# A change to a kernel

A Trainium2 kernel in raw Bass. Each change is traced through the code before it is run; then its result is given, and at the end why.

## The inputs

From the reference program:

~~~python
D_MODEL = 1024
BATCH = 1
SEQ = 1024
DEPTH = 2
CHUNK = 64
Q_BLOCK = 128
RMS_EPS = 1e-6
N_BUCKETS = 32
MAX_DISTANCE = 128
A_HEADS = 4
A_HEAD_DIM = 64
A_V_DIM = 2 * A_HEAD_DIM
A_WIDTH = A_HEADS * A_V_DIM
B_HEADS = 8
B_HEAD_DIM = 64
B_WIDTH = B_HEADS * B_HEAD_DIM
IDX_HEADS = 8
IDX_DIM = 64
TOPK_MAX = 256
BIAS_HEADS = A_HEADS + B_HEADS
L0_WIDTH = A_WIDTH + B_WIDTH
L0_SIZES = (A_HEADS * 2 * A_HEAD_DIM, A_HEADS * 2 * A_HEAD_DIM, A_WIDTH,
            B_WIDTH, B_HEAD_DIM, B_HEAD_DIM,
            IDX_HEADS * IDX_DIM, IDX_DIM, IDX_HEADS,
            L0_WIDTH)
L0_COLS = sum(L0_SIZES)
C_HEADS = 16
C_NOPE = 64
C_ROPE = 32
C_V = 64
Q_LORA = 384
KV_LORA = 256
C_WIDTH = C_HEADS * C_V
ROPE_THETA = 10000.0
L1_SIZES = (Q_LORA, KV_LORA, C_ROPE, C_WIDTH)
L1_COLS = sum(L1_SIZES)
N_EVEN = (DEPTH + 1) // 2
N_ODD = DEPTH // 2
DEPTH_2 = 1
HEAD_DIM = 64
MIX_WIDTH = D_MODEL
ATTN_WIDTH = MIX_WIDTH // 2
FOURIER_WIDTH = MIX_WIDTH - ATTN_WIDTH
Q_PER_KV = 4
def setup_inputs(seed=0):
    out = dict(first_inputs(seed))
    for name, value in second_inputs(seed + 1).items():
        if name != "x":
            out[name + "_2"] = value
    return out
def setup_inputs(seed=0):
    import zlib
    import numpy as np
    out = dict(_drawn_inputs(seed))
    spreads = {}
    factors = {'e_norm': 3.543,
     'e_lam_k1': 5.14,
     'e_lam_q2': 5.408,
     'e_subln': 7.591,
     'o_norm': 8.0,
     'o_q_norm': 8.0,
     'o_kv_norm': 8.0,
     'final_norm': 2.769,
     'rel_bias_2': 4.604,
     'b_ada_2': 3.554,
     'norm_mix_g_2': 8.0,
     'norm_ffn_g_2': 8.0,
     'b_fourier_2': 8.0,
     'q_norm_g_2': 8.0,
     'k_norm_g_2': 8.0,
     'sink_2': 8.0}
    for name, (base, spread) in spreads.items():
        noise = np.random.default_rng([zlib.crc32(name.encode()), seed]).standard_normal(out[name].shape)
        drawn = base * np.exp(spread * noise) if base else spread * noise
        out[name] = __import__('jax').numpy.asarray(drawn.astype(out[name].dtype))
    for name, factor in factors.items():
        out[name] = (out[name] * factor).astype(out[name].dtype)
    return out
~~~

## The kernel

This version passes the check below. Parts that the changes do not touch are left out, as marked.

~~~python
import math
from contextlib import ExitStack
import numpy as np
import concourse.bass as bass
from concourse import mybir
F32 = mybir.dt.float32
F32R = mybir.dt.float32r
I32 = mybir.dt.int32
U32 = mybir.dt.uint32
BF16 = mybir.dt.bfloat16
ALU = mybir.AluOpType
ACT = mybir.ActivationFunctionType
AX = mybir.AxisListType
P = 128
SEQ = 1024
D = 1024
NB = SEQ // P
# ... lines 18 to 29 left out
W_HEADS, W_KV, W_DIM = 8, 2, 64
EXPERTS, CAP, FF = 16, 128, 1024
REL_LEN, REL_ZERO = 512, 255
class Core:
    def __init__(self, nc, ctx):
        self.nc, self.ctx = nc, ctx
        self.scope = ctx
        self.taken = []
    def sb(self, name, shape, dtype=F32):
        return self.scope.enter_context(self.nc.sbuf_tensor(name, shape, dtype))
    def sem(self, name):
        self.taken.append(self.nc.alloc_semaphore(name=name))
        return self.taken[-1]
# ... lines 43 to 52 left out
class Chain:
    def __init__(self, core, name):
        self.sem, self.n, self.eng = core.sem(name), 0, None
    def note(self, ins):
        self.n += 1
        ins.then_inc(self.sem, 1)
    def wait(self):
        self.eng.wait_ge(self.sem, self.n)
    def __call__(self, ins):
        self.note(ins)
# ... lines 63 to 68 stand in the diff
        self.tab1 = k.sb("tab1", [32, 12])
        self.tab2 = k.sb("tab2", [32, 8])
        self.far = k.sb("tab_far", [12, 1])
        self.lamd = k.sb("lamd", [P, 4])
# ... lines 73 to 75 left out
    def load(self, e):
        a, in_ = self.a, self.in_
        e.dma_start(self.t.ident[:], a["c_ident"]).then_inc(in_, 16)
# ... lines 79 to 86 left out
        nc, ps = self.nc, self.t.ps
# ... lines 88 to 90 left out
    def dve_rows(self, e):
        nc, link, ps, rows_ = self.nc, self.link, self.t.ps, self.t.bias_rows
        link.eng = e
        e.wait_ge(self.pe_, 2)
        link(nc.vector.tensor_copy(self.far[:], ps[0:12, 4, 0:1]))
        nc.vector.tensor_scalar(rows_[0:12, :], ps[0:12, 4, :], self.far[:], 8.0, ALU.subtract, ALU.mult).then_inc(self.ready, 1)
# ... lines 97 to 115 left out
    def __init__(self, k, tag, t, src, gain, hT, ndim=D, keep=None, banks=range(4), xbuf=None, junk=None):
        self.nc, self.t, self.src, self.gain, self.hT, self.ndim = k.nc, t, src, gain, hT, ndim
        self.keep, self.banks = keep, banks
        self.kc = ndim // P
        per = min(4, self.kc)
# ... lines 121 to 159 left out
        for _ in self.dve_steps(e):
# ... lines 161 to 191 left out
class SummedNorm:
    BANKS, NG = 4, 2
    def __init__(self, k, tag, t, src, gain, split, whole, xbuf, last, early, mod=None, twice=False, gain_ahead=None):
        self.early, self.ahead = early, gain_ahead
        self.nc, self.t, self.src, self.gain, self.split, self.whole = k.nc, t, src, gain, split, whole
# ... lines 197 to 202 left out
        self.g_in, self.eps_set, self.sums = k.sem(f"{tag}_gin"), k.sem(f"{tag}_eps"), k.sem(f"{tag}_sums")
# ... lines 204 to 219 left out
    def act_roots(self, e):
        e.wait_ge(self.eps_set, 1)
        self.nc.scalar.activation(self.warm[:], self.eps[:], ACT.Sqrt)
        for i in range(2 if self.twice else 1):
            e.wait_ge(self.sums, i + 1)
            self.nc.scalar.activation(self.stat[:, 0, :], self.stat[:, 2, :] if i else self.t.sums[:, 0, 0:NB], ACT.Sqrt,
                                      bias=self.eps[:], scale=1.0 / D).then_inc(self.root, 1)
    def dve_roots(self, e):
# ... lines 228 to 234 left out
        V.tensor_tensor(part(0, self.last), part(0, self.last), part(0, NB), ALU.add).then_inc(self.sums, 1)
# ... lines 236 to 238 left out
        else:
            link(V.reciprocal(first, stat[:, 0, :]))
            link(V.tensor_tensor(stat[:, 2, :], first, first, ALU.mult))
            V.tensor_tensor(stat[:, 2, :], stat[:, 2, :], second, ALU.mult).then_inc(self.sums, 1)
# ... lines 243 to 266 left out
    def dve_move(self, e, b):
        V, t, dst = self.nc.vector, self.t, self.whole[b % 2]
        for i in range(self.NG):
            g, c = b * self.NG + i, 4 * i
            bank = g % self.BANKS
# ... lines 272 to 280 left out
    def act_high(self, e, b):
        e.wait_ge(self.moved, (b + 1) * self.NG)
        self.nc.scalar.activation(self.split[0][:, :, b * P:(b + 1) * P], self.whole[b % 2], ACT.Copy).then_inc(self.highs, 1)
# ... lines 284 to 287 left out
class RowSums:
    def __init__(self, k, tag, t, junk, x=None, gain=None, gain_in=None):
        self.nc, self.t, self.junk, self.x, self.gain, self.gain_in = k.nc, t, junk, x, gain, gain_in
        self.squared, self.weighted = k.sem(f"{tag}_rows_squared"), k.sem(f"{tag}_rows_weighted")
    def square(self, out, rows, i, col):
        return self.nc.scalar.activation(out, rows, ACT.Square, accum_out=self.t.sums[:, i, col:col + 1])
    def act(self, e, at, m, i):
        y, col = at.y[m % 2][:], at.order[m]
        if self.gain is None:
            e.wait_ge(at.y_done, m + 1)
            self.square(self.junk[0], y, 0, col).then_inc(self.squared, 1)
        elif i == 0:
            e.wait_ge(self.weighted, m + 1)
            self.square(y, y, 0, col).then_inc(self.squared, 1)
        else:
            e.wait_ge(self.squared, 2 * m + 1)
            self.square(y, self.x(m), 1, col).then_inc(self.squared, 1)
    def act_half(self, e, at, i):
        m, c = NB - 1, slice(512 * i, 512 * i + 512)
        col = NB if i else at.order[m]
        if self.gain is None:
            e.wait_ge(self.squared, m)
        e.wait_ge(*at.ended(i))
        self.square(self.junk[0][:, c], at.y[m % 2][:, c], 0, col)
        if self.gain is not None:
            e.wait_ge(self.weighted, m + i + 1)
            self.square(self.junk[1][:, c], self.x(m)[:, c], 1, col)
    def dve(self, e, at, m):
        if self.gain is not None:
            e.wait_ge(self.gain_in, 16)
            e.wait_ge(at.y_done, m + 1)
            self.nc.vector.tensor_tensor(self.x(m), at.y[m % 2][:], self.gain, ALU.mult).then_inc(self.weighted, 1)
    def dve_half(self, e, at, i):
        m, c = NB - 1, slice(512 * i, 512 * i + 512)
        if self.gain is not None:
            e.wait_ge(*at.ended(i))
            self.nc.vector.tensor_tensor(self.x(m)[:, c], at.y[m % 2][:, c], self.gain[:, c], ALU.mult).then_inc(self.weighted, 1)
# ... lines 325 to 333 left out
class Projection:
# ... lines 335 to 350 left out
    def load(self, e, i):
# ... lines 352 to 354 left out
        for c, ap in self.strips[i].loads:
            e.dma_start(self.w[slot][:, :, c:c + ap.shape[1]], rows(ap)).then_inc(self.w_in[slot], 16)
    def sp(self, e, after=(), before=None):
# ... lines 358 to 385 left out
    def pe_group(self, e, i, j):
        nc, hT = self.k.nc, self.hT
        s, w, g = self.strips[i], self.w[self.slot[i]], self.turn[i, j]
        bank = self.banks[g % len(self.banks)]
# ... lines 390 to 427 left out
class FirstWeights:
    def __init__(self, k, tag, w, rooms, gain):
        self.w, self.rooms, self.came = w, rooms, k.lasting_sems(f"{tag}_first_in", 2)
        self.gain, self.gain_in = gain, k.lasting_sems(f"{tag}_gain_in", 1)[0]
    def load_gain(self, e, of):
        e.dma_start(self.gain[:], of).then_inc(self.gain_in, 16)
    def load(self, e, half):
        e.dma_start(self.rooms[half], rows(self.w)[:, half * KD // 2:(half + 1) * KD // 2, :]).then_inc(self.came[half], 16)
class SplitProjection(Projection):
# ... lines 437 to 446 left out
    def load_half(self, e, i, half):
        n, (_, ap) = self.strips[i].n, self.strips[i].loads[0]
        if i > (self.first is not None):
            e.wait_ge(self.lows, 2 * i - 1 + half)
        e.dma_start(self.raw[half][:, :, 0:n], rows(ap)[:, half * KD // 2:(half + 1) * KD // 2, :]).then_inc(self.raw_in[half], 16)
# ... lines 452 to 528 left out
    def pe_group(self, e, i, j):
        s, g, slot = self.strips[i], self.turn[i, j], self.slot[i]
        bank = self.banks[g % len(self.banks)]
# ... lines 532 to 534 left out
        for c in range(KD):
            if c % (KD // 2) == 0:
                e.wait_ge(self.lows, 2 * i + c // (KD // 2) + 1)
            if s.kind == "T":
                half, col = s.at(j)
                out, wide, tokens = self.t.ps[:, bank, :], slice(col * P, col * P + P), slice(half * 512, (half + 1) * 512)
            else:
                out, wide, tokens = self.t.ps[:, bank, 0:s.n], slice(0, s.n), slice(j * P, (j + 1) * P)
            wh, wl = self.w[slot][:, c, wide], self.low[slot][:, c, wide]
            xh, xl = (x[:, c, tokens] for x in self.norm.split)
# ... lines 545 to 568 left out
class GateTurnedSpill:
# ... lines 570 to 575 left out
    def put(self, strip):
        def put(e, at, ps):
# ... lines 578 to 582 left out
            return self.nc.scalar.nop()
# ... lines 584 to 597 left out
    def __init__(self, block, maps, values, chunk=None, joined=False, out=None, after=None):
        self.block, self.maps, self.values, self.chunk, self.joined = block, maps, values, chunk, joined
        self.out, self.after = out, after
        self.width = maps[0].width
        self.nk = self.width // P
        self.groups = [(c, min(4, self.nk - c)) for c in range(0, self.nk, 4)]
        self.sides = (0,) if joined else (0, 1)
class Turn:
    def __init__(self, n, engine, moved, slot, used):
# ... lines 607 to 617 stand in the diff
        width = max(u.width for u in pairs)
        self.p = tiles.get("p") or [sb(f"{tag}_p{i}", [P, width]) for i in range(4)]
        self.pT = [sb(f"{tag}_pT{i}", [P, 4 * P]) for i in range(4)]
        self.mixT = tiles.get("mixT") or [sb(f"{tag}_mixT{i}", [P, self.per, P]) for i in range(2)]
        self.stat = sb(f"{tag}_stat", [P, 6, 8])
        self.y = tiles.get("y") or [sb(f"{tag}_y{i}", [P, D]) for i in range(2)]
# ... lines 624 to 626 left out
        self.over = tiles.get("over") or [sb(f"{tag}_over{i}", [P, P]) for i in range(2)]
# ... lines 628 to 634 left out
        if heads:
            self.normed = sem(f"{tag}_normed")
            self.mix = [sb(f"{tag}_mix{i}", [P, heads * P]) for i in range(2)]
# ... lines 638 to 641 left out
        for u, pair in enumerate(pairs):
# ... lines 643 to 649 left out
            if heads and u % self.per == heads + 2:
# ... lines 651 to 654 left out
            if rows and u >= 2 * self.per and u % self.per == rows.TURN:
# ... lines 656 to 660 left out
            elif rows and u >= 2 * self.per and u % self.per == rows.TURN + 1:
# ... lines 662 to 672 left out
    def S(self, u, side):
        if self.pairs[u].width > 512:
            return self.t.ps[:, 2 * side:2 * side + 2, :].rearrange("p b n -> p (b n)")
        return self.t.ps[:, 2 * side + u % 2, :]
    def steps(self):
        U = len(self.pairs)
# ... lines 679 to 687 left out
    def pe_scores(self, e, *heads):
        nc = self.k.nc
        todo = []
        for u, side in heads:
# ... lines 692 to 698 left out
        for c, side, u in sorted(todo):
            pair = self.pairs[u]
# ... lines 701 to 704 left out
    def pe_turn(self, e, u, g):
        nc, pair = self.k.nc, self.pairs[u]
        c, n = pair.groups[g]
        for side in pair.sides:
# ... lines 709 to 714 left out
            for j in range(n):
                last = nc.tensor.transpose(self.t.ps[:, x.bank, j * P:(j + 1) * P],
                                           self.p[2 * (u % 2) + side][:, (c + j) * P:(c + j + 1) * P], self.t.ident[:])
            last.then_inc(self.turned, 1)
    def pe_sum(self, e, u):
        nc, pair = self.k.nc, self.pairs[u]
        if u:
            e.wait_ge(self.mixed, u)
        if self.aside:
            self.aside(e, u)
        if not pair.joined:
            e.wait_ge(self.inverse, self.inverse_by[u])
            nc.tensor.transpose(self.t.ps[:, 6, P:2 * P], self.over[u % 2][:], self.t.ident[:])
# ... lines 728 to 741 left out
    def chunk_ready(self, e, n, c):
        if c < self.heads:
            e.wait_ge(self.moved["dve"], self.turns[self.per * n + self.heads + 2, "mix"].moved)
        else:
            e.wait_ge(self.mixed, self.per * n + max(0, c - (KD - self.per)) + 1)
    def pe_pieces(self, e, pieces):
        nc, t = self.k.nc, self.t
        for n, h, c in pieces:
# ... lines 750 to 756 left out
            if self.split:
                last = self.split.pe(e, n, h, c)
# ... lines 759 to 765 left out
    def pe(self, e):
        for far, nxt, cur in self.steps():
            groups = len(self.pairs[cur].groups) if cur is not None else 0
            first = [(far, 0)] if far is not None else []
            second = [(nxt, 1)] if nxt is not None else []
            if self.tiled and far in (0, 1):
# ... lines 772 to 777 stand in the diff
                self.pe_scores(e, *(second + first if self.tiled else second))
            if groups > 1:
                self.pe_turn(e, cur, 1)
            if cur is not None:
                self.pe_turn_mix(e, cur)
                if self.rows:
                    self.rows.pe(e, self, cur)
# ... lines 785 to 790 stand in the diff
            self.rows.pe_end(e, self)
        else:
            self.pe_pieces(e, self.last_pieces())
    def pe_turn_mix(self, e, u):
        if (u, "mix") not in self.turns:
# ... lines 796 to 800 left out
        for c in range(self.heads):
            last = self.k.nc.tensor.transpose(self.t.ps[:, x.bank, c * P:(c + 1) * P], self.mix[n % 2][:, c * P:(c + 1) * P],
                                              self.t.ident[:])
        last.then_inc(self.turned, 1)
    def dve_move_mix(self, e, u):
# ... lines 806 to 809 left out
        if n == 0:
            e.wait_ge(self.gained, 1)
        e.wait_ge(self.turned, x.n + 1)
        flat = lambda ap: ap[:, 0:self.heads, :].rearrange("p c n -> p (c n)")
        self.k.nc.vector.scalar_tensor_tensor(flat(self.mixT[n % 2]), self.t.ps[:, x.bank, 0:self.heads * P], self.gain[:],
                                              flat(self.gate), ALU.mult, ALU.mult).then_inc(self.moved["dve"], 1)
    def move(self, e, engine, u, g):
        pair = self.pairs[u]
        n = pair.groups[g][1] * P
        for side in pair.sides:
# ... lines 820 to 825 left out
            dst, src = self.pT[x.slot][:, 0:n], self.t.ps[:, x.bank, 0:n]
# ... lines 827 to 830 left out
    def act_exp(self, e, u, side):
        nc, pair, v = self.k.nc, self.pairs[u], 2 * u + side
# ... lines 833 to 850 left out
    def act(self, e):
        self.k.nc.scalar.activation(self.warm[:], self.t.ident[:, 0:1], ACT.Exp)
        for _, nxt, cur in self.steps():
# ... lines 854 to 857 left out
            if cur is not None:
                for g in range(len(self.pairs[cur].groups)):
                    self.move(e, "act", cur, g)
                if self.rows:
                    self.rows.act(e, self, cur)
                if self.split:
                    self.split.act(e, self, cur)
# ... lines 865 to 880 left out
    def dve_top(self, e, u, side):
# ... lines 882 to 885 left out
        S, top, far = self.S(u, side), st[:, 0, s], None
# ... lines 887 to 899 left out
        else:
            if m.adds[0][0] and m.sink is None:
                far = st[:, 4, s]
                link.note(nc.vector.reduce_max(far, S[:, 0:m.adds[0][0]], AX.X))
            link(add_max(*m.adds[0]))
        if far is not None:
            nc.vector.tensor_scalar(st[:, 1, s], top, far, -self.scale, ALU.max, ALU.mult).then_inc(self.topped, 1)
# ... lines 907 to 934 left out
    def dve_out(self, e, u):
# ... lines 936 to 939 left out
        if u % self.per == 0:
            if n >= 2:
                e.wait_ge(self.made, 2 * (n - 1))
                if self.heads:
                    e.wait_ge(self.turned, self.turns[u - 2 * self.per + self.heads + 2, "mix"].n + 1)
# ... lines 945 to 960 left out
        for far, nxt, cur in self.steps():
# ... lines 962 to 982 left out
    def load_gate(self, e, n, half, gateT_d):
        if n:
            if half == 0 and self.heads:
                e.wait_ge(self.moved["dve"], self.turns[self.per * (n - 1) + self.heads + 2, "mix"].moved)
# ... lines 987 to 989 left out
        e.dma_start(self.gate[:, c, :], gateT_d[self.order[n], :, c, :]).then_inc(self.gate_in[half], 16)
# ... lines 991 to 1013 left out
class OutSplit:
# ... lines 1015 to 1019 left out
        scope = k.scope
# ... lines 1021 to 1024 left out
        k.scope = scope
# ... lines 1026 to 1030 left out
    def load(self, e, w):
        for i in range(2):
            e.dma_start(self.raw[:, 2 * i:2 * i + 2, :], rows(w)[:, self.FIRST + 2 * i:self.FIRST + 2 * i + 2, :]).then_inc(self.raw_in[i], 16)
# ... lines 1034 to 1077 left out
class RowLogits:
    TURN, COL, CONST = 2, 384, 256
    def __init__(self, k, a, t, gain, y):
        self.nc, self.t, self.a, self.gain, self.y = k.nc, t, a, gain, y
# ... lines 1082 to 1084 left out
        scope = k.scope
# ... lines 1086 to 1088 left out
        k.scope = scope
# ... lines 1090 to 1098 left out
    def load(self, e):
        e.dma_start(self.wr[:], rows(self.a["w_router_2"][0])).then_inc(self.g_in, 16)
# ... lines 1101 to 1128 left out
    def pe(self, e, at, u):
        b = u // at.per - 2
        if b >= 0 and u % at.per == self.TURN:
            e.wait_ge(at.y_done, b + 1)
            for i in range(2):
# ... lines 1134 to 1136 left out
                self.turn(x.bank, self.y[b], i).then_inc(at.turned, 1)
# ... lines 1138 to 1156 left out
    def pe_end(self, e, at):
        last = at.last_pieces()
        at.pe_pieces(e, last[:KD])
        e.wait_ge(at.exped, 2 * len(at.pairs))
# ... lines 1161 to 1167 left out
        e.wait_ge(at.mixed, len(at.pairs))
# ... lines 1169 to 1182 left out
    def act(self, e, at, u):
        b = u // at.per - 2
        if b >= 0 and u % at.per == self.TURN:
            if b >= 2:
                e.wait_ge(at.turned, at.turns[u - 2 * at.per + 1, "part"].n + 1)
            for i in range(2):
                x = at.turns[u, "row", i]
                e.wait_ge(at.turned, x.n + 1)
                self.nc.scalar.activation(*self.moved(b, x.bank, i), ACT.Copy).then_inc(at.moved["act"], 1)
            self.square(e, b).then_inc(self.squared, 1)
        elif b >= 0 and u % at.per == self.TURN + 1:
# ... lines 1194 to 1197 left out
            self.nc.scalar.activation(self.parts[b % 2][:], self.t.ps[:, x.bank, 0:P], ACT.Copy).then_inc(at.moved["act"], 1)
    def act_end(self, e, at):
        e.wait_ge(at.turned, at.turns[len(at.pairs) - 1, "part"].n + 1)
# ... lines 1201 to 1226 left out
def layer0(k, a, t):
    with ExitStack() as persist:
        k.scope = persist
# ... lines 1230 to 1233 left out
        k.scope = persist
# ... lines 1235 to 1242 left out
        with ExitStack() as proj:
            k.scope = proj
            gate = layer0_project(k, a, t, early, qaT, kaT, va, qbT, kb, vw, sel, bias)
# ... lines 1246 to 1298 left out
        self.nc, self.t, self.src, self.gain, self.x = k.nc, t, src, gain, room.x
        self.gains, self.junk = room.relu[0][:], room.turned[:]
        self.split = [k.sb(f"l0_hT{part}", [P, KD, SEQ], F32R) for part in "hl"]
# ... lines 1302 to 1359 left out
class SplitStrips:
    BANKS = range(4, 8)
# ... lines 1362 to 1373 left out
    def load_own(self, e, i):
        e.dma_start(self.own[i], rows(self.strips[i].loads[0][1])).then_inc(self.own_in, 16)
# ... lines 1376 to 1402 left out
    def pe_group(self, e, i, j):
        nc, s, g = self.k.nc, self.strips[i], self.turn[i, j]
        bank = self.BANKS[g % 4]
# ... lines 1406 to 1459 left out
def layer0_project(k, a, t, early, qaT, kaT, va, qbT, kb, vw, sel, bias):
# ... lines 1461 to 1469 left out
    gate = GateStrips(k, [t.bias_rows[:], k.sb("l0_gate", [P, 512])[:]], t.gateT_d)
# ... lines 1471 to 1555 left out
        block = s.enter_context(nc.Block())
# ... lines 1557 to 1698 left out
    return gate
def layer0_attend(k, a, t, qaT, kaT, va, qbT, kb, vw, sel, bias, gate):
    nc = k.nc
    with ExitStack() as scope:
        k.scope = scope
# ... lines 1704 to 1712 left out
        squared, done, gained, ops = k.sem("l0_squared"), k.sem("l0_pool_done"), k.sem("l0_gained"), 0
# ... lines 1714 to 1745 left out
        pairs = []
        for n, b in enumerate(order):
# ... lines 1748 to 1750 left out
            for h in range(A_HEADS):
                maps = [Map(qaT[r, h, q], kaT[r, h, 0:w], w, [near(h, b)]) for r in halves]
                pairs.append(Pair(b, maps, lambda c, _, h=h: va[:, c, h * A_V:(h + 1) * A_V], joined=True,
                                  out=(n % 2, slice(h * A_V, (h + 1) * A_V)), after=lambda e, n=n, h=h: squares(e, n, h)))
            for c in range(B_HEADS // 2):
# ... lines 1756 to 1760 left out
                    maps.append(Map(qbT[r, c, q], kb[r, 0, 0:w], w, adds))
                pairs.append(Pair(b, maps, lambda j, _: vw[:, j, 0:B_DIM], A_HEADS + c))
        def add_end(e, n, y):
            e.wait_ge(x_in[n % 2], 16 * (n // 2 + 1))
# ... lines 1765 to 1771 stand in the diff
        first = FirstWeights(k, "l1", a["o_w_in"][0][:, 0:n], first_rooms, t.next_gain)
        early_rows = k.sb("l0_early_rows", [P, D])[:]
        block = scope.enter_context(nc.Block())
        @block.sync
        def _(e):
            e.dma_start(subln[:], a["e_subln"][0].unsqueeze(1), allow_slow_non_contiguous=True).then_inc(gain_in, 16)
            gate.wait_stored(e)
            for half in range(2):
                at.load_gate(e, 0, half, t.gateT_d)
            e.dma_start(wo[:], rows(a["e_w_o"][0])).then_inc(w_in, 16)
# ... lines 1782 to 1794 left out
            e.wait_ge(at.exped, 2 * len(pairs))
# ... lines 1796 to 1809 left out
        def _(e):
            e.wait_ge(gain_in, 16)
            nc.gpsimd.tensor_scalar(subln[:], subln[:], 1.0 - LAM_INIT, None, ALU.mult).then_inc(gained, 1)
# ... lines 1813 to 1818 left out
def layer1(k, a, t, before):
    nc = k.nc
    KQ, KK = Q_LORA // P, KV_LORA // P
    with ExitStack() as persist:
        k.scope = persist
# ... lines 1824 to 1828 left out
        with ExitStack() as proj:
            k.scope = proj
            gate = layer1_project(k, a, t, proj, lat, qlT, klT, raw, early, before)
        k.scope = persist
        return layer1_attend(k, a, t, lat, qlT, klT, raw, gate, early)
# ... lines 1834 to 1858 left out
def layer1_project(k, a, t, scope, lat, qlT, klT, raw, early, before):
    nc = k.nc
    k.scope = scope
# ... lines 1862 to 1869 left out
    gate = GateTurnedSpill(k, "l1", t.gateT_d, [flat[0][:, 0:512], flat[0][:, 512:1024]])
# ... lines 1871 to 1881 left out
        block = s.enter_context(nc.Block())
# ... lines 1883 to 1936 left out
class Modulation:
# ... lines 1938 to 1952 left out
    def load(self, e, i):
        part, c = i // 4, i % 4 * 2
        e.dma_start(self.w[i % 2][:], rows(self.W[c * P:(c + 2) * P, part * self.n:(part + 1) * self.n])).then_inc(self.w_in[i % 2], 16)
# ... lines 1956 to 1962 left out
    def step(self, e, i):
# ... lines 1964 to 1980 left out
        if i % 4 == 3:
            pool.nop().then_inc(self.whole, 1)
# ... lines 1983 to 1995 left out
class HeadPairs:
    def __init__(self, k, a, t, lat, qlT, klT, raw, gate, early):
        self.k, self.nc, self.a, self.t, self.gate = k, k.nc, a, t, gate
        self.cos, self.sin, self.rope_in, self.wqr_in, self.wv_in = early.cos, early.sin, early.rope_in, early.wqr_in, early.wv_in
        sb, sem = k.sb, k.sem
# ... lines 2001 to 2013 left out
        self.gain = ql[:, 2 * SEQ:3 * SEQ]
# ... lines 2015 to 2082 left out
    def bank(self, u, side, part):
# ... lines 2084 to 2122 left out
    def sp(self, e):
# ... lines 2124 to 2126 left out
        self.gate.wait_stored(e)
# ... lines 2128 to 2295 left out
        for far, _, cur in self.steps():
# ... lines 2297 to 2331 left out
    def act_project(self, e, f, bank):
# ... lines 2333 to 2336 left out
        self.nc.scalar.activation(dst[:, half], self.t.ps[:, bank, :], ACT.Copy).then_inc(self.proj_high, 1)
# ... lines 2338 to 2372 left out
    def act(self, e, ada):
# ... lines 2374 to 2380 left out
        def split_rope():
            e.wait_ge(self.wqr_in, 48)
            for c in range(3):
                if c == 2:
                    self.gate.wait_stored(e)
# ... lines 2386 to 2425 left out
        for _, nxt, cur in self.steps():
# ... lines 2427 to 2481 left out
    def dve_project(self, e, f, bank):
# ... lines 2483 to 2488 left out
        self.nc.vector.tensor_tensor(low[:, half], self.t.ps[:, bank, :], high[:, half].bitcast(F32), ALU.subtract).then_inc(self.proj_low, 1)
# ... lines 2490 to 2590 left out
        for far, nxt, cur in self.steps():
# ... lines 2592 to 2643 left out
        k.scope = scope
        at = HeadPairs(k, a, t, lat, qlT, klT, raw, gate, early)
        ada = Modulation(k, a, t, early)
        block = scope.enter_context(k.nc.Block())
# ... lines 2648 to 2664 left out
class ModulationRows:
# ... lines 2666 to 2670 left out
    def pe(self):
        self.nc.tensor.transpose(self.t.ps[0:self.NM, 7, 0:P], self.t.mod[:], self.t.ident[:]).then_inc(self.turned, 1)
# ... lines 2673 to 2680 left out
def mixing(k, a, t, ufT, qtok, gain, before):
    with ExitStack() as persist:
        k.scope = persist
# ... lines 2684 to 2689 left out
        k.scope = persist
# ... lines 2691 to 2697 left out
        k.scope = persist
# ... lines 2699 to 2704 left out
        def load_window(e, wo):
            e.dma_start(bias[:, :, :], offset_bias(t.rel2_d, range(8), P, 3 * P)).then_inc(b_in, 16)
            e.dma_start(sink[:], a["sink_2"].broadcast_to([P, W_HEADS])).then_inc(b_in, 16)
            e.dma_start(wo[:], rows(a["w_out_2"][0])[:, 0:KD // 2, :]).then_inc(w_in, 16)
# ... lines 2709 to 2713 left out
def mixing_project(k, a, t, scope, before, ufT, qtok, v, qT, kk, raw, bd, small, bcol):
    nc, ps = k.nc, t.ps
# ... lines 2716 to 2739 left out
    sums = [k.sb(f"f_sum{i}", [P, SEQ // 4]) for i in range(2)]
# ... lines 2741 to 2746 left out
    block = scope.enter_context(nc.Block())
# ... lines 2748 to 2766 left out
    def _(e):
        def turn(b):
# ... lines 2769 to 2774 left out
            nc.tensor.transpose(ps[:, at + 1, 0:P], ktok[:, b, :], t.ident[:]).then_inc(turned, 1)
# ... lines 2776 to 2821 left out
    def _(e):
# ... lines 2823 to 2825 left out
        heads = ((qtok, W_HEADS, 0), (ktok, W_KV, W_HEADS))
# ... lines 2827 to 2858 left out
def fourier_stage(k, a, t, ufT, yfT, bd, bcol, load_next, next_out, router):
    nc, ps = k.nc, t.ps
    PAIRS, QUARTER = 4, SEQ // 4
    with ExitStack() as scope:
        k.scope = scope
# ... lines 2864 to 2871 left out
        block = scope.enter_context(nc.Block())
        @block.sync
        def _(e):
            for i, n in enumerate(("c_seq_cos", "c_seq_sin")):
                e.dma_start(seq[i][:].rearrange("p b r m -> p b (r m)"), rows(a[n])).then_inc(seq_in[i], 16)
# ... lines 2877 to 2941 left out
def window_attend(k, a, t, yfT, qT, kk, v, keep, bias, first, g1, sink, w_in, b_in, router):
    nc = k.nc
    with ExitStack() as scope:
        k.scope = scope
# ... lines 2946 to 2948 left out
        pairs = []
# ... lines 2950 to 2961 left out
        def add_end(e, b, y):
# ... lines 2963 to 2965 left out
            nc.gpsimd.tensor_tensor(xb[b % 2][:], xb[b % 2][:], t.sums[:, 0, b:b + 1].broadcast_to([P, D]), ALU.mult).then_inc(normed, 1)
            e.wait_ge(normed, b + 1)
            return nc.gpsimd.tensor_tensor(y[:], y[:], xb[b % 2][:], ALU.add)
        split = OutSplit(k, t, first, lambda b: yfT[:, :, b * P:(b + 1) * P], router.under_shift)
        at = PairAttention(k, "a2", t, pairs, W_DIM ** -0.5, True,
                           None, None,
                           (w_in, 32), None, add_end, mover=lambda side: "dve" if side else "act", tiles={"y": keep}, rows=router, split=split,
                           aside=lambda e, u: router.pe_beside(e, at, u))
        added = k.sem("w_added")
        at.end = added, 0
        block = scope.enter_context(nc.Block())
# ... lines 2977 to 2995 left out
        def _(e):
# ... lines 2997 to 2999 left out
            def add(y, c, b, sem):
                nc.vector.scalar_tensor_tensor(y[:, c], xb[b % 2][:, c], t.sums[:, 0, b:b + 1], y[:, c], ALU.mult, ALU.add).then_inc(sem, 1)
# ... lines 3002 to 3022 left out
        k.scope = persist
        weights = ExpertWeights(k, a)
# ... lines 3025 to 3033 left out
class ExpertWeights:
    SLOTS, RAWS = 3, 4
    HK = KD // 2
    GATE, UP, DOWN = range(3)
    def __init__(self, k, a):
# ... lines 3039 to 3041 left out
        self.raw = [k.sb(f"x_raw{i}", [P, self.HK, FF])[:] for i in range(self.SLOTS)]
        self.k = k
        self.w = [[k.sb(f"x_w{i}{part}", [P, self.HK, FF], F32R) for part in "hl"] for i in range(self.SLOTS)]
        self.w_in = k.sems("x_w_in", self.RAWS)
        self.high_made = k.sem("x_w_high")
        self.split = k.sem("x_w_split")
# ... lines 3048 to 3054 left out
    def load(self, e, n, m, x):
        half = slice((n % 2) * self.HK * P, (n % 2 + 1) * self.HK * P)
        src = self.mats[m][x, half, :] if isinstance(x, int) else self.mats[m][bass.ds(x, 1), half, :].rearrange("a b c -> (a b) c")
        e.dma_start(self.raw[n % self.RAWS], rows(src)).then_inc(self.w_in[n % self.RAWS], 16)
# ... lines 3059 to 3063 left out
    def high(self, e, n):
        if n < self.N:
            i = n % self.SLOTS
            e.wait_ge(self.w_in[n % self.RAWS], 16 * (n // self.RAWS + 1))
            if n >= self.SLOTS:
                e.wait_ge(self.used, n - self.SLOTS + 1)
            self.nc.scalar.activation(self.w[i][0][:].rearrange("p k n -> p (k n)"),
                                      self.raw[n % self.RAWS].rearrange("p k n -> p (k n)"), ACT.Copy).then_inc(self.high_made, 1)
    def low(self, e, n, engine=None):
        if n < self.N:
            i = n % self.SLOTS
            e.wait_ge(self.high_made, n + 1)
            high, rest = (x[:].rearrange("p k n -> p (k n)") for x in self.w[i])
            (engine or self.nc.vector).tensor_tensor(rest, self.raw[n % self.RAWS].rearrange("p k n -> p (k n)"), high.bitcast(F32),
                                                     ALU.subtract).then_inc(self.split, 1)
def router_stage(k, a, t, keep, at, gate_w, token, weights, gather):
    nc, ps = k.nc, t.ps
    E, HALF = EXPERTS, NB // 2
    with ExitStack() as scope:
        k.scope = scope
# ... lines 3084 to 3089 left out
        val = k.sb("r_val", [48, CAP])
        idx = k.sb("r_idx", [48, CAP], U32)
        flip = k.sb("r_flip", [48, 2, CAP])
        other = k.sb("r_other", [P, 2 * E])
        later = k.sb("r_later", [P, 2, E])
# ... lines 3095 to 3101 stand in the diff
        const = ps[:, 6, RowLogits.CONST:RowLogits.CONST + E].unsqueeze(1).broadcast_to([P, NB, E])
        @block.sync
        def _(e):
            for n in range(weights.SLOTS):
                weights.load_at(e, n)
            at.stored(e)
        @block.gpsimd
        def _(e):
            for b in range(NB):
                e.wait_ge(scaled, b + 1)
# ... lines 3112 to 3117 stand in the diff
        @block.tensor
        def _(e):
            e.wait_ge(soft, 1)
# ... lines 3121 to 3132 stand in the diff
            nc.scalar.activation(stat[:, 0, :], t.sums[:, 1, 0:NB], ACT.Sqrt, bias=eps[:], scale=1.0 / D).then_inc(root, 1)
            nc.scalar.activation(warm[:], eps[:], ACT.Exp)
            e.wait_ge(sub, 1)
            nc.scalar.activation(a_, a_, ACT.Exp).then_inc(ex, 1)
            at.stored(e)
# ... lines 3138 to 3140 left out
            for n in range(weights.SLOTS):
                weights.high(e, n)
        @block.vector
        def _(e):
# ... lines 3145 to 3147 left out
            nc.vector.tensor_tensor(t.sums[:, 1, last:last + 1], t.sums[:, 1, last:last + 1], t.sums[:, 1, NB:NB + 1], ALU.add).then_inc(summed, 1)
# ... lines 3149 to 3159 left out
            e.wait_ge(turned, 1)
            link(nc.vector.tensor_copy(affT[:], ps[0:48, 0, :]))
            for i in range(CAP // 8):
                c = slice(8 * i, 8 * i + 8)
# ... lines 3164 to 3169 stand in the diff
            e.wait_ge(listed, 1)
            first, first_at = (ps[:, 3, i * E:(i + 1) * E] for i in range(2))
            second, second_at = (other[:, i * E:(i + 1) * E] for i in range(2))
            link(nc.vector.tensor_copy(other[:], ps[:, 1, 0:2 * E]))
# ... lines 3174 to 3178 left out
def expert_stage(k, a, t, gate_w, token, gain, weights, room, gather, gathered):
    nc, ps = k.nc, t.ps
    HK, SLOTS, RAWS, w = weights.HK, weights.SLOTS, weights.RAWS, weights.w
    GATE, UP, DOWN = weights.GATE, weights.UP, weights.DOWN
    w_used, w_split = weights.used, weights.split
    done = lambda x, m: weights.at(x, m) + 2
    LAST = EXPERTS - 1
    with ExitStack() as scope:
        k.scope = scope
# ... lines 3188 to 3200 left out
        block = scope.enter_context(nc.Block())
        flat = lambda ap: ap.rearrange("p k n -> p (k n)")
        @block.sync
        def _(e):
            e.dma_start(g2[:], t.mod_d[5 * D:6 * D].unsqueeze(0).broadcast_to([P, D])).then_inc(small, 16)
            for n in range(SLOTS, 12):
                if n == SLOTS:
# ... lines 3208 to 3239 left out
        def _(e):
            def turn_x(x):
                if x < EXPERTS:
# ... lines 3243 to 3248 left out
                    for c in range(KD):
                        last = nc.tensor.transpose(ps[:, 4 + c // 4, (c % 4) * P:(c % 4 + 1) * P], xg[:, c * P:(c + 1) * P], t.ident[:])
                        if c % 4 == 3:
                            last.then_inc(xturn, 1)
            def turn_h(x):
                e.wait_ge(hready, x + 1)
                for c in range(KD):
                    last = nc.tensor.transpose(ps[:, 2 + c // 4, (c % 4) * P:(c % 4 + 1) * P], h[:, c * P:(c + 1) * P], t.ident[:])
                    if c % 4 == 3:
                        last.then_inc(hturn, 1)
            def chunk(x, lhs, m, bank, i, c):
                n = weights.at(x, m) + i
                high, low = w[n % SLOTS]
                for j, (l, r) in enumerate(((lhs[0], high), (lhs[0], low), (lhs[1], high))):
                    for half in range(2):
                        last = nc.tensor.matmul(ps[:, bank + half, :], l[:, i * HK + c, :], r[:, c, half * 512:(half + 1) * 512],
# ... lines 3265 to 3267 left out
            def gate(x, between=None):
# ... lines 3269 to 3300 left out
            def last_down():
                n = weights.at(LAST, DOWN)
                e.wait_ge(silu, LAST + 1)
                for half in range(2):
                    cols = slice(half * 512, (half + 1) * 512)
                    for i in range(2):
                        e.wait_ge(w_split, n + i + 1)
                        e.wait_ge(hsplit, 2 * LAST + i + 1)
                        high, low = w[(n + i) % SLOTS]
                        for c in range(HK):
                            for j, (l, r) in enumerate(((last_hT[0], high), (last_hT[0], low), (last_hT[1], high))):
# ... lines 3312 to 3318 stand in the diff
                gate(x + 1, x)
                if x == LAST - 1:
                    up(LAST)
                down(x)
# ... lines 3323 to 3447 left out
    t.ps = k.ctx.enter_context(k.nc.psum_tensor("ps", [P, 8, 512], F32))
    t.ident = k.sb("ident", [P, P])
# ... lines 3450 to 3459 left out
    t.sums = k.sb("row_sums", [P, 2, NB + 1])
    return t
def constants():
# ... lines 3463 to 3465 left out
    far = 8 + (np.log(np.maximum(n, 1).astype(np.float32) / np.float32(8)) / np.float32(math.log(16))
# ... lines 3467 to 3492 left out
        k.scope = ctx
        ufT = k.sb("m_ufT", [P, 4, SEQ])
        qtok = k.sb("m_q", [P, NB, W_HEADS * W_DIM])
        gain = k.sb("e_gain", [P, KD])
# ... lines 3497 to 3518 left out
~~~

## The check

Each version is built for the chip and then run in the instruction-level simulator with its race detector on. The run must end, and the outputs must be finite and agree with the reference within bounds. A version can fail by a data race, a semaphore race, a deadlock, NaN or inf, wrong values, a read of memory that it has not written, or a refusal by the build. The simulator fills memory that was never written with NaN and refuses most reads of bytes that still belong to an earlier tile. The race detector takes semaphore waits and drains, with what follows from them, as order. Queue order serves between TensorE's matmuls and transposes, except in the row-tile case below; on another engine it does not order a compute instruction's write after an earlier compute instruction's read, whatever the distance. It also counts as data races, when nothing orders them, two engines on one PSUM bank and 32-partition quadrant, reads included; two matmuls from different row tiles of one tiling mode into one bank and quadrant; and two Pool instructions in which different Q7 cores both read or both write the same 16 partitions, the cores being counted from each operand's start partition. A wait on an engine's compute instruction covers its earlier compute instructions. Most reads of SBUF or PSUM bytes last written under another tensor's name are refused, padding included.

## Change 1, to the kernel above

~~~diff
--- before.py
+++ after.py
@@ -63,6 +63,9 @@
         self.wait()
 def rows(ap):
     return ap.rearrange("(k p) n -> p k n", p=P)
+def keep_busy(k, t, bank, n):
+    for _ in range(n):
+        k.nc.tensor.matmul(t.ps[:, bank, 0:P], t.ident[:], t.ident[:], start=True, stop=True)
 class Tables:
     def __init__(self, k, a, t, onehot, band, lamv, lamp):
         self.nc, self.a, self.t, self.onehot, self.band, self.lamv, self.lamp = k.nc, a, t, onehot, band, lamv, lamp
@@ -607,11 +610,11 @@
         self.n, self.bank, self.engine, self.moved, self.slot, self.used = n, 4 + n % 2, engine, moved, slot, used
 class PairAttention:
     def __init__(self, k, tag, t, pairs, scale, tiled, lhs_out, w_out, w_in, gate_in, add_end, q_ready=None, mover=None,
-                 gate=None, aside=None, heads=0, gain=None, gained=None, tiles={}, sums=None, rows=None, split=None):
+                 gate=None, aside=None, heads=0, gain=None, gained=None, tiles={}, sums=None, rows=None, split=None, busy=0):
         self.k, self.t, self.pairs, self.scale, self.tiled = k, t, pairs, scale, tiled
         self.lhs_out, self.w_out, self.w_in, self.gate_in, self.add_end = lhs_out, w_out, w_in, gate_in, add_end
         self.q_ready, self.gate, self.aside, self.heads, self.gain, self.gained = q_ready, gate, aside, heads, gain, gained
-        self.per, self.sums, self.rows, self.split = len(pairs) // NB, sums, rows, split
+        self.per, self.sums, self.rows, self.split, self.busy = len(pairs) // NB, sums, rows, split, busy
         self.order = [pairs[i * self.per].block for i in range(NB)]
         mover = mover or (lambda side: "act")
         sb, sem = k.sb, k.sem
@@ -772,6 +775,8 @@
                 first, second = ([(0, 0), (0, 1)], []) if far == 0 else ([(1, 0)], [])
             if self.heads:
                 self.pe_scores(e, *second, *first)
+            if far is not None and far < self.per:
+                keep_busy(self.k, self.t, 7, self.busy)
             if groups:
                 self.pe_turn(e, cur, 0)
             if not self.heads:
@@ -785,6 +790,8 @@
                 self.pe_pieces(e, self.pieces(cur))
             if not self.tiled:
                 self.pe_scores(e, *first)
+            if cur is not None and cur < self.per:
+                keep_busy(self.k, self.t, 7, self.busy)
             if cur is not None:
                 self.pe_sum(e, cur)
         if self.rows:
@@ -1765,7 +1772,7 @@
             return nc.gpsimd.tensor_tensor(y[:], y[:], xb[n % 2][:], ALU.add)
         at = PairAttention(k, "a0", t, pairs, A_DIM ** -0.5, True, lambda n, b, c: at.mixT[n % 2][:, c, :], wo,
                            (w_in, 16), g_in, add_end, gate=gT, heads=A_HEADS, gain=subln, gained=gained,
-                           sums=RowSums(k, "l0", t, [k.sb("l0_junk", [P, D])[:]]))
+                           sums=RowSums(k, "l0", t, [k.sb("l0_junk", [P, D])[:]]), busy=2)
         n = (Q_LORA + KV_LORA + C_ROPE) // 2
         first_rooms = [x[:, 0:KD // 2 * n].rearrange("p (k n) -> p k n", n=n)
                        for x in (k.sb("l0_room", [P, EARLY0])[:], kaT[:].rearrange("p h n -> p (h n)"))]
@@ -3095,7 +3102,8 @@
         x_out, summed, root, scaled = k.sem("r_x_out"), k.sem("r_summed"), k.sem("r_root"), k.sem("r_scaled")
         sub, ex, soft, turned, chosen, listed, told = (k.sem(f"c_{n}") for n in ("sub", "exp", "soft", "turned", "chosen", "listed", "told"))
         link = Chain(k, "r_chain")
-        block = scope.enter_context(nc.Block())
+        late = k.sem("c_late")
+        block = scope.enter_context(nc.Block(no_gpsimd_drain=True))
         a_ = aff[:].rearrange("p j (i n) -> p (j i) n", n=32)[:, :, 0:E]
         per = lambda ap: ap.unsqueeze(2).broadcast_to([P, NB, E])
         products = ps[:, 6, RowLogits.COL:RowLogits.COL + NB * E].rearrange("p (b n) -> p b n", n=E)
@@ -3112,6 +3120,7 @@
                 e.dma_start(t.xn_d[b * P:(b + 1) * P, :], keep[b]).then_inc(x_out, 16)
             for n in range(weights.SLOTS):
                 weights.low(e, n, nc.gpsimd)
+            e.wait_ge(weights.split, weights.SLOTS)
             e.wait_ge(x_out, 16 * NB)
             e.wait_ge(told, 1)
             gather(0)
@@ -3121,12 +3130,15 @@
             for j in range(HALF):
                 last = nc.tensor.transpose(ps[0:64, 0, j * P:(j + 1) * P], aff[:, j, :], t.ident[:])
             last.then_inc(turned, 1)
+            e.wait_ge(late, 1)
+            keep_busy(k, t, 7, 28)
             e.wait_ge(chosen, 1)
             nc.tensor.transpose(ps[:, 3, 0:E], val[0:E, :], t.ident[0:E, 0:E])
             nc.tensor.transpose(ps[:, 3, E:2 * E], flip[0:E, 1, :], t.ident[0:E, 0:E])
             for i in range(2):
                 last = nc.tensor.transpose(ps[:, 1, i * E:(i + 1) * E], flip[32:32 + E, i, :], t.ident[32:32 + E, 32:32 + E])
             last.then_inc(listed, 1)
+            keep_busy(k, t, 7, 14)
         @block.scalar
         def _(e):
             e.wait_ge(summed, 1)
@@ -3164,6 +3176,8 @@
                 link(nc.vector.max(val[:, c], affT[:]))
                 link(nc.vector.max_index(idx[:, c], val[:, c], affT[:]))
                 link(nc.vector.match_replace(affT[:], val[:, c], affT[:], TAKEN))
+                if i == CAP // 8 - 5:
+                    nc.vector.nop().then_inc(late, 1)
             nc.vector.tensor_copy(flip[0:E, 1, :], idx[0:E, :])
             nc.vector.tensor_copy(flip[32:48, 0, :], val[32:48, ::-1])
             nc.vector.tensor_copy(flip[32:48, 1, :], idx[32:48, ::-1]).then_inc(chosen, 1)
@@ -3312,7 +3326,9 @@
                                 last = nc.tensor.matmul(ps[:, half, :], l[:, i * HK + c, :], r[:, c, cols],
                                                         start=i + c + j == 0, stop=i == 1 and c == HK - 1 and j == 2)
                     last.then_inc(last_made, 1)
+            keep_busy(k, t, 7, 10)
             turn_x(0)
+            keep_busy(k, t, 7, 6)
             gate(0)
             for x in range(LAST):
                 up(x)
~~~

### Trace

1. Hunks in order.
 - `keep_busy`: n fp32 matmuls, `t.ident` as both operands, into `t.ps[:, bank, 0:P]`, `start=True, stop=True`.
 - `PairAttention.__init__`: new argument `busy=0`, stored as `self.busy`.
 - `pe`, upper: `keep_busy(..., 7, self.busy)` when `far < self.per`, bank 7.
 - `pe`, lower: the same when `cur < self.per`, before `pe_sum`.
 - Layer 0: `busy=2`.
 - `router_stage`: new semaphore `c_late`; the block takes `no_gpsimd_drain=True`.
 - Router Pool: `e.wait_ge(weights.split, weights.SLOTS)` before the `x_out` wait.
 - Router PE: a wait on `late`, 28 matmuls in bank 7, and 14 more after `listed`.
 - Router DVE: a `nop` at `i == CAP // 8 - 5` raises `late`.
 - Expert PE: 10 matmuls before `turn_x(0)`, 6 before `gate(0)`, bank 7.

2. Operand legality of `keep_busy`. `t.ident` is `k.sb("ident", [P, P])`, whose default dtype is F32, so both operands are 128 x 128 fp32 in SBUF. The output is 128 partitions by 128 fp32 columns, 512 bytes of one 2 KiB bank. The start partition is 0 for every operand and K and M are both 128, so the whole array is one tile. Every stage that gets the call already uses `t.ident[:]` in PE transposes, so it was loaded under its own name; the load is `e.dma_start(self.t.ident[:], a["c_ident"])`. Its values are finite. Repeated writes to the same bytes are all PE in one tile position, for which queue order counts. Legal.

3. Does the flag hurt another group? The Trainium skill's PSUM page says a `first_mm` matmul clears the `has_written` bits of the whole 2 KiB bank on the quadrants written. Each call therefore destroys any accumulation open anywhere in bank 7, not only in columns 0 to 127. The question at each site is whether a group is open in bank 7, and whether another engine touches the bank.

4. Layer 0 attention. There are 4 A pairs and 4 B pairs per block, so `per` = (8*8)//8 = 8. `busy=2` gives two matmuls at each far = 0..7 and two at each cur = 0..7.
 Printed bank users: scores are in `2 * side` or `2 * side + u % 2`, banks 0 to 3; turns are in `4 + n % 2`, banks 4 and 5; `pe_sum` transposes into bank 6. The remaining candidate for bank 7 is the output product in `pe_pieces`, whose bank line is left out.
 When does that first run? For block n = 0, `chunk_ready` for c < 4 needs the mix turn of u = 6 moved by DVE, and for c = 4 needs `mixed` >= max(0, 4 - 0) + 1 = 5, up to 8 for c = 7. The chunk with c = 7 thus needs `mixed` = 8, which needs `pe_sum(7)`. That call follows `self.pe_pieces(e, self.pieces(cur))` and the lower `keep_busy` at cur = 7.
 So the product of block 0 cannot finish before the last `keep_busy`. If it finished inside the first eight steps, PE would wait for its own later work.

5. Could it begin at cur = 7, leaving a group open over that last `keep_busy`? The printed consumers show the rhythm. `dve_out` at the start of block n >= 2 waits `self.made, 2 * (n - 1)`: both halves of block n-2 must be made by block n, so they likely belong to block n-1. `RowLogits.pe` likewise takes block b at `u // at.per - 2`, that is in block b+2. With this, block 0's pieces lie in u = 8 to 15. The body of `pieces` is left out, so a first chunk at u = 7 cannot be excluded by a printed line, but nothing printed puts one there.
 Step far = 7 has cur below 7, so the upper site is safer still.

6. Other engines on bank 7 in this block. Readers of the product must follow a PE increment for that product, and PE starts and completes matmuls in program order, so such a wait also covers the earlier `keep_busy` matmuls. Readers of banks 0 to 6 are in other banks. Work of the previous project stage lies before a block boundary, and the attention block starts its own PE stream. `far = 0` is met with `cur` None, and both conditions test for None first. No collision shows.

7. Row tiles: 64-deep scores may use half-array tiles, but they write banks 0 to 3. Bank 7 gets only full-array matmuls from these calls. The window attention passes no `busy`, so `range(0)` adds nothing beside its router products in bank 6.

8. `late`. The DVE loop runs i = 0..15 (CAP 128 / 8). At i = 11 a `nop` increments `late` once. PE waits for 1 after raising `turned`. DVE's loop needs only `turned`, already raised by the last transpose, and `link` waits on DVE's own chain. PE then goes on to `chosen`, raised after i = 15. There is no cycle.
 The skill's PSUM page warns that a sequencer `nop` is no completion signal. Does PE read anything on the strength of `late`? It issues only ident matmuls into bank 7; `val` and `flip` are still read after `e.wait_ge(chosen, 1)`. The warning therefore does no harm here.

9. Router banks. Transposes write bank 0, later banks 3 and 1; `const` and `products` are in bank 6. DVE's copy of bank 0 comes before `late`, and its reads of banks 1 and 3 run beside `keep_busy` in bank 7, a different bank. No printed router instruction names bank 7. The 14 trailing matmuls increment nothing; the PE is still drained at the block's end, since only the Pool drain is dropped.

10. The dropped Pool drain. Which Pool work could be unfinished at the end? Eight stores of `keep[b]` add 16 each to `x_out`, and Pool waits for 16 * 8 = 128. Three `weights.low(e, n, nc.gpsimd)` each raise `weights.split`, and Pool now waits for 3. ExpertWeights raises it only in `low`; for n = 0..2 the caller here is Pool, so the count 3 means all three subtractions landed. Later `low` calls (n >= 3) come from the expert stage after the boundary, so they cannot fill this count.
 Could a wait in sequencer order be passed by? Pool reaches the boundary only after its waits, so others are ordered after these instructions by semaphore.

11. `gather(0)` is last and has no wait behind it here. Its body is left out. It is given to the expert stage together with `gathered`, which suggests its completion is counted there. `token` and the gather callback are arguments of `router_stage`, so the index is not in the printed scoped buffers `r_val`, `r_idx`, `r_flip`, `r_other`, `r_later`, and Pool's printed operands are `keep`, `weights` and `xn_d`. Reuse of the scoped bytes meets no pending printed Pool access. The hidden gather body remains a small risk.

12. Expert stage. Before `turn_x(0)` PE writes bank 7 ten times; `turn_x` then writes banks 4 and 5; six more go to bank 7 before `gate(0)`. All groups of `gate`, `up` and `down` start after both calls, so even if gate uses bank 7 no group is open, and its first `start` overwrites. An engine reading gate results must wait for a later PE instruction, which covers these matmuls. Readers of banks 4 and 5 are in other banks.

13. Weighing. No printed line yields a certain fault. The riskiest new access is the bank 7 matmul at cur = 7 in layer 0, held off by `cur < self.per` with the block-later rhythm of `self.made, 2 * (n - 1)`. Next is the Pool drain, replaced by `e.wait_ge(weights.split, weights.SLOTS)` and the `x_out` wait. The outputs do not depend on the added products. The forecast is a pass, with the remaining doubt in the bodies of `pieces` and `gather`.

Verdict before the run: it passes the check (chance of passing: 84 in 100).

### Result

The version passed the check. It also gave the right result on a Trainium2 chip.

## Why change 1 passed

A near version failed with a semaphore race:

~~~text
SemaphoreRace: DVE (I-26184) increments semaphore 204:x_w_split from 3 to 4 and is not ordered after SP (I-22355)'s wait for it >= 2, which can be met by Pool (I-22106) (incremented it to 2) and also by this update: on hardware the wait may pass after either.
~~~

From that version to this one:

~~~diff
--- before.py
+++ after.py
@@ -3121,4 +3121,5 @@
             for n in range(weights.SLOTS):
                 weights.low(e, n, nc.gpsimd)
+            e.wait_ge(weights.split, weights.SLOTS)
             e.wait_ge(x_out, 16 * NB)
             e.wait_ge(told, 1)
~~~

Dropping the Pool drain with `nc.Block(no_gpsimd_drain=True)` was the easiest place to break. Pool runs `weights.low(e, n, nc.gpsimd)` for n = 0, 1, 2, and each raises `x_w_split` by 1. The later waits on `x_out` and `told` count DMAs and another signal, so they do not show that these subtractions completed. The added `e.wait_ge(weights.split, weights.SLOTS)` holds Pool until the count is 3, before it leaves the block.

The near version lacked only that line. Its message names DVE raising `x_w_split` from 3 to 4, unordered after SP's wait for >= 2, which Pool's increment to 2 can also meet. The SP wait and its place are not printed; likely it guards reuse of a raw weight buffer in the expert stage. With no drain and no wait, Pool's three increments were not fixed before the next block's. With the wait, the count is at least 3 before Pool leaves the router block, so a later wait for 2 is already met and DVE's fourth increment cannot decide it.

The rule, that a wait must not be satisfiable by different unordered increments, comes from the message. The skill's GPSIMD page adds that an instruction's completion gates what waits on its semaphore.

The trace in hindsight. The forecast was right. Step 10 decided it: three Pool increments, a wait for 3, and later calls excluded from the count. It did not trace the expert stage's waits on `x_w_split`, where the near version's message probably lies.

Step 5 rested on the left-out body of `pieces` and an analogy with `RowLogits`, which serves the window attention. Step 6 argued without the product's bank line, step 9 assumed that PE is still drained at the block's end, and step 11 left the body of `gather` open. The passing run settles these doubts for the checker, and the chip run gave the right result.

To carry over. When a block's Pool drain is dropped, check that Pool waits on the semaphore of its own last compute instructions before leaving the block, and list later waits on that semaphore that another engine's increments could also meet.
